# A change to a kernel

A Trainium2 kernel in raw Bass. Each change is traced through the code before it is run; then its result is given, and at the end why.

## The inputs

From the reference program:

~~~python
D_MODEL = 1024
BATCH = 1
SEQ = 256
DEPTH = 2
GRID_W = 64
CTX_LEN = 256
EPS = 1e-6
ROPE_THETA = 10000.0
Q_BLOCK = 128
FOURIER_WIDTH = D_MODEL // 4
FOURIER_GROUPS = 4
FOURIER_GROUP_DIM = FOURIER_WIDTH // FOURIER_GROUPS
DIFF_WIDTH = D_MODEL - FOURIER_WIDTH
DIFF_HEAD_DIM = 64
DIFF_V_DIM = 2 * DIFF_HEAD_DIM
DIFF_HEADS = DIFF_WIDTH // DIFF_V_DIM
IN_WIDTH_EVEN = 3 * DIFF_WIDTH + FOURIER_WIDTH
ATTN_SCALE = DIFF_HEAD_DIM ** -0.5
LAMBDA_STD = 0.1
CONV_WIDTH = 31
D_FF = -(-8 * D_MODEL // (3 * 256)) * 256
N_A_LAYERS = DEPTH // 2
N_B_LAYERS = DEPTH - N_A_LAYERS
D_RNN = D_MODEL
RG_HEADS = 4
RG_BLOCK = D_RNN // RG_HEADS
CONV_W = 4
RG_C = 8.0
HEAD_DIM = 128
N_HEADS = D_MODEL // HEAD_DIM
D_ATT = N_HEADS * HEAD_DIM
MOBA_BLOCK = 256
MOBA_TOPK = 3
Q_CHUNK = 16
NEG_INF = -1e30
_drawn_inputs = setup_inputs
def setup_inputs(seed=0):
    out = dict(first_inputs(seed))
    for name, value in second_inputs(seed + 1).items():
        if name != "x":
            out[name + "_2"] = value
    return out
def setup_inputs(seed=0):
    import zlib
    import numpy as np
    out = dict(_drawn_inputs(seed))
    spreads = {}
    factors = {'ev_lambda_q2': 8.0,
     'od_pw1_b': 8.0,
     'od_dw_b': 6.042,
     'od_ln_g': 3.55,
     'od_ln_b': 7.726,
     'od_pw2_b': 5.187,
     'norm_g_2': 5.685,
     'rg_conv_b_2': 7.574,
     'rg_b_a_2': 8.0,
     'rg_b_x_2': 8.0,
     'kv_norm_g_2': 8.0,
     'kv_mod_b_2': 8.0,
     'final_norm_g_2': 2.795}
    for name, (base, spread) in spreads.items():
        noise = np.random.default_rng([zlib.crc32(name.encode()), seed]).standard_normal(out[name].shape)
        drawn = base * np.exp(spread * noise) if base else spread * noise
        out[name] = jnp.asarray(drawn.astype(out[name].dtype))
    for name, factor in factors.items():
        out[name] = (out[name] * factor).astype(out[name].dtype)
    return out
~~~

## The kernel

This version passes the check below. Parts that the changes do not touch are left out, as marked.

~~~python
from contextlib import ExitStack
import concourse.bass as bass
from concourse import mybir
F32 = mybir.dt.float32
R32 = mybir.dt.float32r
BF16 = mybir.dt.bfloat16
ALU = mybir.AluOpType
ACT = mybir.ActivationFunctionType
AX_X = mybir.AxisListType.X
P = 128
D = 1024
KT = D // P
S = 256
NT = S // P
# ... lines 15 to 22 left out
RG_CONV = 4
# ... lines 24 to 32 left out
V_MOD0, V_KV, V_MOD1 = 12, 15, 17
JOBS = list(range(2, 20))
STAGES = [("in", 10), ("out", 4), ("ffn0", 3 * FCH), ("pw1", 8), ("pw2", 4), ("ffn1", 3 * FCH),
          ("rg_in", 8), ("rg_out", 4), ("kv", 8), ("att_in", 8), ("att_out", 4)]
BASE = {}
_n = 0
for _name, _count in STAGES:
    BASE[_name] = _n
    _n += _count
UNITS = _n
ROW_GROUPS = [
# ... lines 44 to 46 left out
    [("od_dw_b", 8), ("od_ln_g", 8), ("od_ln_b", 8), ("od_pw2_b", 8),
     ("rg_conv_b_2", 8), ("rg_b_a_2", 8), ("rg_b_x_2", 8), ("rg_lambda_2", 8), ("rg_conv_w_2", 32),
# ... lines 49 to 56 left out
WHOLE = {"ss": NT, "ms": 1, "rstd": 1, "xn": NT, "tr": 2 * KT, "full": KT, "hi": KT, "lo": KT}
SPLIT = {"full": KT, "hi": KT, "lo": KT}
TILED = {"ss": 2 * NT, "ms": NT, "rstd": NT, "xn": NT, "tr": NT * KT, "full": NT * KT, "hi": NT * KT, "lo": NT * KT}
# ... lines 60 to 62 left out
STEPS = [("n_x", WHOLE), ("n_ctx", WHOLE),
         ("sub", {"ss": 12, "ms": 1, "rstd": 1, "xn": NT, "tr": 2 * HEADS, "full": HEADS, "hi": HEADS, "lo": HEADS}),
# ... lines 65 to 67 left out
         ("n_rg", {**TILED, "ss": NT}), ("rg", SPLIT), ("rg_out", PRODUCT), ("n_kv", TILED), ("n_att", {"tr": 2 * KT, **SPLIT}),
         ("ao", {"tr": 2 * KT, "hi": KT, "lo": KT}), ("att_out", PRODUCT), ("n_last", RESCALED), ("last", GATED)]
STEPS_BEFORE = {}
_seen = {}
for _stage, _adds in STEPS:
    for _kind, _count in _adds.items():
        STEPS_BEFORE[_kind, _stage] = _seen.get(_kind, 0)
        _seen[_kind] = _seen.get(_kind, 0) + _count
# ... lines 76 to 82 stand in the diff
    return 4 if n < 4 else 4 + n % 2
def o_bank(n):
    return 5 if n < 4 else 6 + n % 2
def at(base, i=None, step=0):
    return base if i is None else i * step + base
def build(nc, t_in, out):
    with ExitStack() as ctx:
        sems = {}
        def sem(name):
            if name not in sems:
                sems[name] = ctx.enter_context(nc.semaphore(name))
            return sems[name]
        def seen(kind, stage, n):
            return sem(kind), STEPS_BEFORE[kind, stage] + n
        ARENA = 16512
        def place(name, shape, offset, dtype=F32):
            return nc.alloc_sbuf_tensor_at(name, shape, dtype, offset=ARENA + offset)
# ... lines 100 to 106 left out
        xT_hi = place("xT_hi", [P, KT, S], 164 * KB, R32)
        xT_lo = place("xT_lo", [P, KT, S], 172 * KB, R32)
# ... lines 109 to 113 left out
        SMALL = [200 * KB]
# ... lines 115 to 128 left out
        FOUR_G = SMALL[0]
        four_g = small("four_g", [P, 2, 2, P])
        tap_waves = place("tap_waves", [P, 320], FOUR_G)
        few_waves = place("few_waves", [P, NT, 64], FOUR_G + 1280)
# ... lines 133 to 139 left out
        rstd = small("rstd", [P, 12])
        neg_half = small("neg_half", [P, 12])
        lam_tmp = small("lam_tmp", [P, 8])
        mx = small("mx", [P, 2, 2])
        nb = small("nb", [P, 2, 2])
# ... lines 145 to 150 stand in the diff
        ada_rows = place("ada_rows", [P, 2, 512], BIG + 8 * KB)
        silu_pad = place("silu_pad", [P, KT, 32], BIG + 12 * KB)
        ada_sel = place("ada_sel", [P, 4], BIG + 13 * KB)
        ctx_junk = place("ctx_junk", [P, NT, D], BIG + 18 * KB)
        lam_in = place("lam_in", [P, 4, 64], BIG + 16 * KB)
# ... lines 156 to 199 left out
        RUP = S + RG_CONV - 1
        ru_pad = place("ru_pad", [P, KT, RUP], BIG)
        gT = place("gT", [P, KT, S], BIG + 9 * KB)
        rg_tok = place("rg_tok", [P, NT, 512], BIG + 17 * KB)
        uc = place("uc", [P, KT, S], BIG + 21 * KB)
        r_gate = place("r_gate", [P, KT, S], BIG + 29 * KB)
        i_gate = place("i_gate", [P, KT, S], BIG + 37 * KB)
        b_seq = place("b_seq", [P, KT, S], BIG)
        y_full = place("y_full", [P, KT, S], S1)
# ... lines 209 to 221 left out
        bank = [ctx.enter_context(nc.psum_tensor(f"bank{i}", [P, 512], F32)) for i in range(8)]
# ... lines 223 to 225 left out
        s_hi, s_lo, s_used = sem("w_hi"), sem("w_lo"), sem("w_used")
# ... lines 227 to 230 left out
        def pc(name, k=0, n=1):
            return pcol[:, COL[name] + k:COL[name] + k + n]
        def mc(v, k=0, n=KT):
            return mcol[:, v * KT + k:v * KT + k + n]
# ... lines 235 to 318 left out
        def _(pool):
# ... lines 320 to 378 left out
            for n in range(2 * NT):
                t, cols = n // 2, slice(512 * (n % 2), 512 * (n % 2) + 512)
                pool.tensor_tensor(x[:, t, cols], x[:, t, cols], bias_gate[:, cols], ALU.add).then_inc(sem("x_bias"), 1)
# ... lines 382 to 392 left out
            pow_tiles("n_rg")
            pool.wait_ge(sem("xres"), 16)
            pool.memset(ru_pad[:, :, 0:RG_CONV - 1], 0.0).then_inc(sem("ru_zero"), 1)
            for n, name in enumerate(("rg_w_a_2", "rg_w_x_2")):
# ... lines 397 to 405 stand in the diff
            load_job(16, mod[1], D, range(2))
            pow_tiles("n_kv")
            load_job(16, mod[1], D, range(2, 4))
            load_job(17, mod[1], 2 * D)
            pow_tiles("n_last")
        @block.scalar
        def _(act):
            def split_hi(u, i=None):
                if u >= UNITS:
                    return
                n = u + ADA0
                act.wait_ge(landed[n % N_LAND], at(32 * (n // N_LAND + 1), i, 32))
                if u >= N_SPLIT:
                    act.wait_ge(s_used, at(u - N_SPLIT + 1, i, 6))
                act.activation(w_hi[u % N_SPLIT][:, :], w_land[n % N_LAND][:, :], ACT.Copy).then_inc(s_hi, 1)
            def job_copy(q, i=None):
# ... lines 422 to 424 left out
                act.activation(job_rows[:, :], COLS[:, 256:512], ACT.Copy).then_inc(s_rows, 1)
# ... lines 426 to 437 left out
            def full_hi(stage, full, hi, ks=range(KT)):
                for n, k in enumerate(ks):
                    act.wait_ge(*seen("full", stage, n + 1))
                    act.activation(hi[:, k, :], full[:, k, :], ACT.Copy).then_inc(sem("hi"), 1)
            def tile_hi(stage, full, hi, unit, residual_steps=None):
                for n in range(NT * KT):
# ... lines 444 to 446 left out
                    if n == KT:
                        split_hi(unit)
                    act.wait_ge(*seen("full", stage, n + 1))
                    act.activation(hi[:, k, t * P:t * P + P], full[:, k, t * P:t * P + P], ACT.Copy).then_inc(sem("hi"), 1)
            def gate_copy(stage, dst=None, b=4):
                dst = gate if dst is None else dst
                act.wait_ge(*seen("gmm", stage, 1))
                for h in range(2):
                    act.activation(dst[:, 512 * h:512 * h + 512], bank[b + h][:, :], ACT.Copy).then_inc(sem("gate"), 1)
# ... lines 456 to 478 left out
            act.activation(silu_c[:, :, :], pcol[:, COL["c"]:COL["c"] + 24].rearrange("p (c k) -> p c k", c=3),
                           ACT.Silu).then_inc(sem("silu_c"), 1)
            act.wait_ge(sem("silu_zero"), 1)
            act.activation(silu_pad[:, :, 0:2], pcol[:, COL["c"]:COL["c"] + 16].rearrange("p (c k) -> p k c", c=2),
                           ACT.Silu).then_inc(sem("silu_pad"), 1)
# ... lines 484 to 495 left out
            act.activation(ada_rows[:, 0, :], bank[0][:, :], ACT.Copy).then_inc(sem("ada0_rows"), 1)
            act.wait_ge(sem("ada0_used"), ADA0)
            act.activation(ada_rows[:, 1, :], bank[1][:, :], ACT.Copy).then_inc(sem("ada0_rows"), 1)
# ... lines 499 to 502 left out
            def turn_copy(dst, h0, nh, tok):
# ... lines 504 to 506 left out
                act.activation(dst[:, h0:h0 + nh, tok:tok + P],
                               bank[(4, 6 if n < 8 else 5)[n % 2]][:, 0:nh * P].rearrange("p (h s) -> p h s", h=nh),
                               ACT.Copy).then_inc(sem("turn_out"), 1)
# ... lines 510 to 517 left out
            for c in range(5):
                if c == 2:
                    act.wait_ge(sem("lam_dot"), 2)
                    act.activation(lam_tmp[:, 2:4], lam_tmp[:, 0:2], ACT.Exp).then_inc(sem("lam_exp"), 1)
                    act.wait_ge(sem("sp_abs"), 1)
                    act.activation(sp_c[:, 1, :], sp_c[:, 0, :], ACT.Exp, scale=-1.0).then_inc(sem("sp_exp"), 1)
# ... lines 524 to 528 left out
                if c == 1:
                    act.wait_ge(sem("four_gmm"), 1)
                    act.activation(four_g[:, :, :, :].rearrange("p c f n -> p (c f n)"), bank[2][:, :], ACT.Copy).then_inc(sem("four_gs"), 1)
# ... lines 532 to 540 left out
                if c == 2:
                    act.wait_ge(s_used, 6)
                    for t in range(NT):
                        act.activation(k_ctx[:, t, :], bank[2 + t][:, :], ACT.Copy).then_inc(sem("in_act"), 1)
                if c == 3:
                    act.wait_ge(s_used, 8)
                    act.wait_ge(sem("turn"), 8)
                    for t in range(NT):
                        act.activation(k_ctx[:, t, 0:256], bank[2 + t][:, 0:256], ACT.Copy).then_inc(sem("in_act"), 1)
                        act.activation(v_tok[:, t, 0:256], bank[2 + t][:, 256:512], ACT.Copy).then_inc(sem("in_act"), 1)
            ITS = [(h, t) for h in range(HEADS) for t in range(NT)]
            def exps(n):
                for c in range(2):
# ... lines 554 to 556 left out
                    act.activation(prob[:, n % 2, c, :], bank[2 * (n % 2) + c][:, :], ACT.Exp, scale=0.125,
                                   bias=nb[:, n % 2, c:c + 1], accum_out=esum[:, n % 2, c:c + 1]).then_inc(sem("d_exp"), 1)
            def head_out(n):
# ... lines 560 to 562 left out
                act.activation(o, bank[o_bank(n)][:, 0:P], ACT.Copy, scale=rsum[:, n % 2, 0:1]).then_inc(sem("d_o"), 1)
# ... lines 564 to 568 left out
            def late_values(src):
                act.wait_ge(*((s_used, 10) if src == 0 else (sem("in_ctx"), 1)))
                for t in range(NT):
                    act.activation(v_tok[:, (NT if src == 0 else 0) + t, 256:768], bank[6 + t][:, :], ACT.Copy).then_inc(sem("in_act"), 1)
# ... lines 573 to 575 left out
            for n in range(len(ITS)):
# ... lines 577 to 581 left out
                act.activation(diffT[:, n % 2, :, :].rearrange("p k s -> p (k s)"), bank[turn_bank(n)][:, :], ACT.Copy).then_inc(sem("d_diffT"), 1)
# ... lines 583 to 589 left out
            for f in range(2):
                act.wait_ge(sem("four_ft"), f + 1)
                act.activation(ftT[:, f, :], bank[f][:, :], ACT.Copy).then_inc(sem("four_fts"), 1)
            full_hi("sub", o_full, xT_hi, range(HEADS))
            act.wait_ge(sem("four_y"), 1)
            for f in range(2):
                act.activation(xT_hi[:, HEADS + f, :], bank[6][:, 256 * f:256 * f + 256], ACT.Copy).then_inc(sem("four_hi"), 1)
# ... lines 597 to 610 left out
            def ffn(layer, loops, first_job):
# ... lines 612 to 614 left out
                def silu(c, u, i=None):
                    act.wait_ge(s_used, at(u + 2, i, 6))
                    for t in range(NT):
                        act.activation(silu_g[:, t, :], bank[t][:, 0:256], ACT.Silu).then_inc(sem("silu_g"), 1)
                def hidden_hi(c, i=None):
                    act.wait_ge(sem("h_turn"), at(off + c + 1, i, 2))
                    act.activation(hT_hi[:, :, :].rearrange("p k s -> p (k s)"), bank[6][:, :], ACT.Copy).then_inc(sem("hT_hi"), 1)
# ... lines 622 to 647 left out
            def spectrum_out(c):
                act.wait_ge(sem("spec_mm"), c + 1)
                dst = spec[:, c, :] if c < 4 else few_spec[:, :]
                act.activation(dst, bank[6 + c % 2][:, :], ACT.Copy).then_inc(sem("spec_out"), 1)
            def conv_out(k):
                act.wait_ge(sem("conv_mm"), 2 * (k // 2) + 2)
                act.activation(conv[:, k, :], bank[(6, 0, 1, 6)[k // 2]][:, 256 * (k % 2):256 * (k % 2) + 256], ACT.Identity,
                               bias=pc("od_dw_b", k)).then_inc(sem("conv_whole"), 1)
# ... lines 656 to 658 left out
            for c in range(4):
                if c > 0:
                    split_hi(BASE["pw1"] + 2 * c + 2)
                split_hi(BASE["pw1"] + 2 * c + 3)
# ... lines 663 to 668 left out
                for t in range(NT):
                    act.wait_ge(sem("pw1_ag"), 2 * c + t + 1)
                    act.activation(ag_tok[:, t, 256:512], ag_tok[:, t, 256:512], ACT.Sigmoid).then_inc(sem("pw1_sig"), 1)
# ... lines 672 to 676 left out
            for k in range(KT):
                act.wait_ge(sem("ln_norm"), k + 1)
                act.activation(xfull[:, k, :], csq[:, k, :], ACT.Silu, scale=pc("od_ln_g", k),
                               bias=pc("od_ln_b", k)).then_inc(sem("full"), 1)
                act.wait_ge(*seen("full", "ln", k + 1))
                act.activation(xT_hi[:, k, :], xfull[:, k, :], ACT.Copy).then_inc(sem("hi"), 1)
# ... lines 683 to 691 left out
            tile_hi("n_rg", xfull, xT_hi, BASE["rg_in"] + 2)
            base = BASE["rg_in"]
            def rg_rows(c):
                act.wait_ge(s_used, base + 2 * c + 2)
                if c >= 1:
                    act.wait_ge(sem("rg_in_turn"), c)
                for t in range(NT):
                    act.activation(rg_tok[:, t, :], bank[2 * (c % 2) + t][:, :], ACT.Copy).then_inc(sem("rg_in_tok"), 1)
            def rg_turned(c, func=ACT.Copy):
                act.wait_ge(sem("rg_in_turn"), c + 1)
                for g in range(2):
                    k = 4 * (c % 2) + 2 * g
                    dst = ru_pad[:, k:k + 2, RG_CONV - 1:RUP] if c < 2 else gT[:, k:k + 2, :]
                    act.activation(dst, bank[4 + g][:, :].rearrange("p (k s) -> p k s", k=2), func).then_inc(sem("rg_turned"), 1)
            def rg_sigmoids(g):
                n, h = RG_GROUPS[g]
# ... lines 708 to 716 stand in the diff
                        act.wait_ge(sem("rg_sig"), rg_sigs(0, k))
                        act.activation(b_seq[:, k, :], r_gate[:, k, :], ACT.Tanh, scale=sp_c[:, 7, k:k + 1]).then_inc(sem("rg_th"), 1)
            split_hi(base + 3)
            rg_rows(0)
            act.wait_ge(sem("ru_zero"), 1)
            rg_turned(0)
            split_hi(base + 4)
            split_hi(base + 5)
            rg_rows(1)
            job_copy(15)
            rg_turned(1)
            split_hi(base + 6)
            act.wait_ge(sem("sp_done"), 1)
# ... lines 730 to 755 stand in the diff
                if c > 0 or stage == "att_in":
                    split_hi(BASE[stage] + 2 * c + 2)
                split_hi(BASE[stage] + 2 * c + 3)
                if (stage, c) in (("kv", 2), ("att_in", 1)):
                    job_copy(16 if stage == "kv" else 17)
                act.wait_ge(s_used, BASE[stage] + 2 * c + 2)
                for t in range(NT):
                    if c < 2:
                        if c == 1:
                            act.wait_ge(sem(f"{stage}_turn"), t + 1)
                        act.activation(a_tok[:, t, :], bank[2 * (c % 2) + t][:, :], ACT.Copy).then_inc(sem(f"{stage}_tok"), 1)
                    else:
                        func = ACT.Copy if stage == "kv" else ACT.Silu
                        act.activation(dst[:, t, 512 * (c - 2):512 * (c - 2) + 512], bank[2 * (c % 2) + t][:, :],
                                       func).then_inc(sem(f"{stage}_rows"), 1)
            for stage, dst, turned_dst in (("kv", av, akT), ("att_in", ag, aqT)):
                if stage == "att_in":
                    full_hi("n_att", kv_full, xT_hi)
                for c in range(4 if stage == "kv" else 2):
                    copies(stage, c, dst)
                    if c < 2:
                        for t in range(NT):
                            n = 2 * c + t
                            act.wait_ge(sem(f"{stage}_turn"), n + 1)
                            act.activation(turned_dst[:, 4 * c:4 * c + 4, t * P:t * P + P],
                                           bank[4 + n % 2][:, :].rearrange("p (h s) -> p h s", h=4),
                                           ACT.Copy).then_inc(sem(f"{stage}_turned"), 1)
            A_ITS = [(h, t) for h in range(A_HEADS) for t in range(NT)]
            base = BASE["att_in"]
            def a_exp(n):
# ... lines 786 to 790 left out
                act.activation(ap_[:, n % 2, 0:keys], bank[2 + n % 2][:, 0:keys], ACT.Exp, scale=float(P) ** -0.5,
                               bias=nb[:, n % 2, 0:1], accum_out=esum[:, n % 2, 0:1]).then_inc(sem("a_exp"), 1)
            def gate_rows(c):
                act.wait_ge(s_used, base + 2 * c + 2)
                for t in range(NT):
                    act.activation(ag[:, t, 512 * (c - 2):512 * (c - 2) + 512], bank[t][:, :], ACT.Copy).then_inc(sem("att_in_rows"), 1)
            split_hi(base + 6)
            a_exp(0)
            for n, (h, t) in enumerate(A_ITS):
# ... lines 800 to 804 left out
                act.activation(apT[:, n % 2, 0:t + 1, :].rearrange("p k s -> p (k s)"),
                               bank[4 + n % 2][:, 0:(t + 1) * P], ACT.Copy).then_inc(sem("a_apT"), 1)
# ... lines 807 to 817 left out
            for c in range(2):
                for t in range(NT):
                    part = ag[:, t, 512 * c:512 * c + 512]
                    act.activation(part, part, ACT.Silu).then_inc(sem("ag_silu"), 1)
            for k in range(KT):
                act.wait_ge(*seen("tr", "ao", 4 * (k // 2) + 4))
                act.activation(xT_hi[:, k, :], bank[4 + k // 2][:, 256 * (k % 2):256 * (k % 2) + 256], ACT.Copy).then_inc(sem("hi"), 1)
# ... lines 825 to 827 left out
        def _(dve):
            count = [0]
            def link(ins):
                count[0] += 1
                ins.then_inc(sem("dve_chain"), 1)
                dve.wait_ge(sem("dve_chain"), count[0])
# ... lines 834 to 856 left out
            def job_cols(q, i=None):
                v = JOBS[q]
                dve.wait_ge(*((s_sums, q + 1) if q < 3 else (s_red, at(q - 2, i, 1))))
                if i is None:
                    dst, bias = mcol[:, v * KT:v * KT + KT], pcol[:, v * KT + (32 if v >= V_MOD0 else 0):][:, 0:KT]
                else:
                    dst = mcol[:, bass.ds(i * KT + v * KT, KT)]
                    bias = pcol[:, bass.ds(i * KT + (v * KT + (32 if v >= V_MOD0 else 0)), KT)]
                if q < 3:
                    dve.tensor_tensor(dst, COLS[:, 0:KT], bias, ALU.add).then_inc(s_cols, 1)
                    return
                turned = COLS[:, 0:256].rearrange("p (b g r) -> p g b r", b=2, g=4)[:, :, :, 0]
                dve.tensor_tensor(dst.rearrange("p (g b) -> p g b", g=4), turned, bias.rearrange("p (g b) -> p g b", g=4),
                                  ALU.add).then_inc(s_cols, 1)
            def norm_stats(stage, src, dst, n=NT, width=D):
                dve.wait_ge(*seen("ss", stage, n))
                dve.tensor_scalar(ms[:, 0:n], ss[:, 0:n], 1.0 / width, EPS, ALU.mult, ALU.add).then_inc(sem("ms"), 1)
                dve.wait_ge(*seen("rstd", stage, 1))
                if dst is not None:
                    for t in range(NT):
                        dve.tensor_scalar(dst[:, t, :], src[:, t, :], rstd[:, t:t + 1], None, ALU.mult).then_inc(sem("xn"), 1)
            def mod_cols(g, v_scale):
                link(dve.scalar_tensor_tensor(out=a_col[:, :], in0=mc(v_scale), scalar=1.0, in1=g, op0=ALU.add, op1=ALU.mult))
            def full_lo(stage, full, hi, lo, banks, a, b, ks=range(KT), turns=2 * KT, whole=False):
                if whole:
                    dve.wait_ge(*seen("tr", stage, turns))
                def low(n):
                    dve.wait_ge(*seen("hi", stage, n + 1))
                    dve.tensor_tensor(lo[:, ks[n], :], full[:, ks[n], :], hi[:, ks[n], :].bitcast(F32),
                                      ALU.subtract).then_inc(sem("lo"), 1)
                for n, k in enumerate(ks):
# ... lines 888 to 894 left out
                    ins.then_inc(sem("full"), 1)
# ... lines 896 to 898 left out
            def gate_diag(stage, col, dst=None):
                g = (gate if dst is None else dst)[:, :].rearrange("p (k f) -> p k f", k=KT)
                dve.tensor_tensor(g, ident[:, :].unsqueeze(1).broadcast_to([P, KT, P]),
                                  col.unsqueeze(2).broadcast_to([P, KT, P]), ALU.mult).then_inc(sem("diag"), 1)
            parts_done = [0]
            def residual(c, t, b, wait):
# ... lines 905 to 909 left out
                dve.tensor_tensor(x[:, t, cols], x[:, t, cols], part, ALU.add).then_inc(sem("xres"), 1)
            def tile_mean(stage, t, squares):
                dve.wait_ge(*seen("ss", stage, squares))
                mean_sq = ms[:, t:t + 1]
                if stage == "n_rg":
                    dve.tensor_scalar(mean_sq, ss[:, t:t + 1], 1.0 / D, EPS, ALU.mult, ALU.add).then_inc(sem("ms"), 1)
                else:
                    link(dve.tensor_tensor(mean_sq, ss[:, 2 * t:2 * t + 1], ss[:, 2 * t + 1:2 * t + 2], ALU.add))
                    dve.tensor_scalar(mean_sq, mean_sq, 1.0 / D, EPS, ALU.mult, ALU.add).then_inc(sem("ms"), 1)
# ... lines 919 to 921 left out
            def tile_operand(stage, full, hi, lo, shift, banks, between, unit, squares=2 * NT):
                def low(n):
                    t, k = n // KT, n % KT
                    cols = slice(t * P, t * P + P)
                    dve.wait_ge(*seen("hi", stage, n + 1))
                    dve.tensor_tensor(lo[:, k, cols], full[:, k, cols], hi[:, k, cols].bitcast(F32),
                                      ALU.subtract).then_inc(sem("lo"), 1)
                for n in range(NT * KT):
# ... lines 930 to 941 left out
                    dve.tensor_scalar(full[:, k, t * P:t * P + P], bank[banks[t][k // 4]][:, P * (k % 4):P * (k % 4) + P],
                                      a_col[:, k:k + 1], mc(shift, k, 1), ALU.mult, ALU.add).then_inc(sem("full"), 1)
# ... lines 944 to 952 left out
            dve.tensor_tensor(ada_sel[:, :].rearrange("p (h c) -> p h c", h=2), by_group[:, 0, :, 0:2], by_group[:, 1, :, 0:2],
                              ALU.add).then_inc(sem("ada_sel"), 1)
# ... lines 955 to 961 left out
            for n, dst in enumerate((mcol[:, 0:2 * KT], mcol_ctx[:, :])):
                dve.tensor_tensor(dst.rearrange("p (v h b) -> p v h b", v=2, h=2), turned[:, :, :, :, n], bias0,
                                  ALU.add).then_inc(sem("ada0_cols"), 1)
# ... lines 965 to 971 left out
            def lambda_dots():
                rows_turned(2, bank[3])
                dve.wait_ge(sem("lam_in"), 64)
                for n in range(2):
                    dve.tensor_tensor_reduce(lam_junk[:, n, :], lam_in[:, 2 * n, :], lam_in[:, 2 * n + 1, :], 1.0, 0.0,
                                             ALU.mult, ALU.add, lam_tmp[:, n:n + 1]).then_inc(sem("lam_dot"), 1)
# ... lines 978 to 980 left out
                dve.scalar_tensor_tensor(out=sp_c[:, 0, :], in0=sp_c[:, 2, :], scalar=2.0, in1=lam,
                                         op0=ALU.mult, op1=ALU.add).then_inc(sem("sp_abs"), 1)
            def softplus_lambda():
# ... lines 984 to 998 left out
                dve.tensor_scalar(sp_c[:, 7, :], sp_c[:, 5, :], -RG_C, None, ALU.mult).then_inc(sem("sp_done"), 1)
# ... lines 1000 to 1010 left out
            def rotate(src, t, n):
# ... lines 1012 to 1022 left out
                dve.tensor_tensor(o4[:, :, 1, :], s4[:, :, 0, :], c4[:, :, 1, :], ALU.add).then_inc(sem("rot"), 1)
            plan = [((s_used, 2), 0, 512, 0), ((s_used, 4), 2, 256, 2), ((sem("in_lat"), 1), 0, 512, 4),
# ... lines 1025 to 1061 left out
            for n, (h, t) in enumerate(ITS):
# ... lines 1063 to 1072 left out
                dve.scalar_tensor_tensor(out=diff[:, b, :], in0=prob[:, b, 1, :], scalar=rsum[:, b, 1:2],
                                         in1=prob[:, b, 0, :], op0=ALU.mult, op1=ALU.add).then_inc(sem("d_diff"), 1)
# ... lines 1075 to 1094 left out
            for f in range(2):
                dve.tensor_tensor(xT_lo[:, HEADS + f, :], bank[6][:, 256 * f:256 * f + 256],
                                  xT_hi[:, HEADS + f, :].bitcast(F32), ALU.subtract).then_inc(sem("four_lo"), 1)
# ... lines 1098 to 1184 left out
            def glu(c):
                dve.wait_ge(s_used, BASE["pw1"] + 2 * c + 2)
                if c >= 1:
                    dve.wait_ge(sem("pw1_u"), 2 * c)
                for t in range(NT):
                    dve.tensor_tensor(ag_tok[:, t, :], bank[2 * (c % 2) + t][:, :], pw1_bias[:, c, :], ALU.add).then_inc(sem("pw1_ag"), 1)
# ... lines 1191 to 1194 left out
            def times_taps(c):
# ... lines 1196 to 1208 left out
                dve.tensor_tensor(z_im[:, cols], cross[:, 0:256], cross[:, 256:512], ALU.add).then_inc(sem("conv_z"), 1)
            def few_times_taps(n, rows, after):
# ... lines 1211 to 1214 left out
                dve.tensor_tensor(few_z[rows, :], prod[rows, 0:256], prod[rows, 256:512], ALU.add).then_inc(sem("conv_few_z"), 1)
# ... lines 1216 to 1237 left out
            link(dve.tensor_scalar(mean[:, :], bank[4][:, 0:S], 1.0 / D, None, ALU.mult))
# ... lines 1239 to 1244 left out
            dve.tensor_scalar(ms[:, 0:NT], bank[4][:, 0:S].rearrange("p (t s) -> p t s", t=NT)[:, :, 0], 1.0 / D, EPS,
                              ALU.mult, ALU.add).then_inc(sem("ms"), 1)
# ... lines 1247 to 1253 left out
            for k in range(KT):
                dve.wait_ge(*seen("hi", "ln", k + 1))
                dve.tensor_tensor(xT_lo[:, k, :], xfull[:, k, :], xT_hi[:, k, :].bitcast(F32),
                                  ALU.subtract).then_inc(sem("lo"), 1)
            gate_diag("pw2", mc(8))
            link(dve.tensor_tensor(b_col[:, :], mc(8), pc("od_pw2_b", 0, KT), ALU.mult))
# ... lines 1260 to 1262 left out
            mod_cols(pc("ffn_norm_g", KT, KT), 10)
# ... lines 1264 to 1271 left out
                dve.wait_ge(*seen("xn", "n_final", t + 1))
                dve.tensor_tensor(x[:, t, :], xn[:, t, :], bias_gate[:, :], ALU.mult).then_inc(sem("x_final"), 1)
            tile_mean("n_rg", 0, 1)
            dve.wait_ge(sem("x_final"), NT)
# ... lines 1276 to 1281 stand in the diff
                dve.wait_ge(sem("rg_b"), k + 1)
                dve.tensor_tensor_scan(uc[:, k, :], r_gate[:, k, :], i_gate[:, k, :], 0.0, ALU.mult,
                                       ALU.add).then_inc(sem("rg_h"), 1)
            for c in range(2):
# ... lines 1286 to 1291 left out
                dve.wait_ge(sem("rg_turned"), 2 * c + 2)
                for tap in range(RG_CONV):
                    w = COL["rg_conv_w_2"] + tap * KT
                    for e in range(4):
                        k = 4 * c + e
                        src = ru_pad[:, k, tap:tap + S]
                        if tap == 0:
                            ins = dve.tensor_scalar(uc[:, k, :], src, pcol[:, w + k:w + k + 1], pc("rg_conv_b_2", k),
                                                    ALU.mult, ALU.add)
                        else:
                            dve.wait_ge(sem("rg_conv"), 4 * (RG_CONV * c + tap - 1) + e + 1)
                            ins = dve.scalar_tensor_tensor(out=uc[:, k, :], in0=src, scalar=pcol[:, w + k:w + k + 1],
                                                           in1=uc[:, k, :], op0=ALU.mult, op1=ALU.add)
                        ins.then_inc(sem("rg_conv"), 1)
# ... lines 1306 to 1339 stand in the diff
            for stage in ("kv", "att_in"):
                if stage == "att_in":
                    job_cols(16)
                    dve.wait_ge(s_cols, 17)
                    mod_cols(pc("norm_g_2", KT, KT), V_MOD1 + 1)
                    dve.wait_ge(s_used, BASE["att_in"])
                    full_lo("n_att", kv_full, xT_hi, xT_lo, bank[2:6], lambda k: a_col[:, k:k + 1],
                            lambda k: mc(V_MOD1, k, 1))
# ... lines 1348 to 1358 left out
            def a_max(n):
# ... lines 1360 to 1363 left out
                link(dve.reduce_max(mx[:, b, 0:1], bank[2 + b][:, 0:keys], AX_X))
# ... lines 1365 to 1374 left out
            for n in range(len(A_ITS)):
# ... lines 1376 to 1380 left out
                link(dve.reciprocal(rsum[:, n % 2, 0:1], esum[:, n % 2, 0:1]))
# ... lines 1382 to 1392 left out
            for k in range(KT):
                dve.wait_ge(*seen("hi", "ao", k + 1))
                dve.tensor_tensor(xT_lo[:, k, :], bank[4 + k // 2][:, 256 * (k % 2):256 * (k % 2) + 256],
                                  xT_hi[:, k, :].bitcast(F32), ALU.subtract).then_inc(sem("lo"), 1)
# ... lines 1397 to 1408 left out
        def _(pe):
            def three(dst, hi, lo, whi, wlo, start, stop):
                pe.matmul(dst, hi, whi, start=start, stop=False)
                pe.matmul(dst, hi, wlo, start=False, stop=False)
                return pe.matmul(dst, lo, whi, start=False, stop=stop)
            def unit_wait(u, i=None):
                pe.wait_ge(s_lo, at(u + 1, i, 6))
            def half(u, j, hi, lo, banks, last=None, ready=None, ts=range(NT), ks=range(4), part=False):
                wh = w_hi[u % N_SPLIT][:, :].rearrange("p (k n) -> p k n", k=4)
                wl = w_lo[u % N_SPLIT][:, :].rearrange("p (k n) -> p k n", k=4)
                for t in ts:
                    for k in ks:
                        if ready is not None and ADDS[ready]["lo"] == NT * KT:
                            pe.wait_ge(*seen("lo", ready, KT * t + 4 * j + k + 1))
                        elif ready is not None and t == 0:
                            pe.wait_ge(*seen("lo", ready, min(4 * j + k + 1, ADDS[ready]["lo"])))
                        kt = 4 * j + k
                        ins = three(banks[t][:, :], hi[:, kt, t * P:t * P + P], lo[:, kt, t * P:t * P + P],
                                    wh[:, k, :], wl[:, k, :], kt == 0, kt == KT - 1)
                    if part and j == 1 and t == 0:
                        ins.then_inc(sem("part"), 1)
                if last is not None:
                    ins.then_inc(last, 1)
                return ins
            def turn_norm(stage, src, banks):
                pe.wait_ge(*seen("xn", stage, NT))
                for k in range(KT):
                    for t in range(NT):
                        pe.transpose(banks[k // 2][:, 256 * (k % 2) + t * P:256 * (k % 2) + t * P + P],
                                     src[:, t, k * P:k * P + P], ident[:, :]).then_inc(sem("tr"), 1)
            def turn_tile(stage, t, banks):
                pe.wait_ge(*seen("xn", stage, t + 1))
                for k in range(KT):
                    pe.transpose(bank[banks[t][k // 4]][:, P * (k % 4):P * (k % 4) + P],
                                 xn[:, t, k * P:k * P + P], ident[:, :]).then_inc(sem("tr"), 1)
            def first_chunk(stage, u, banks, turned=False):
                if not turned:
                    turn_tile(stage, 0, banks)
                for j in range(2):
                    unit_wait(u + j)
                    half(u + j, j, xT_hi, xT_lo, bank[0:2], None, stage, (0,))
                turn_tile(stage, 1, banks)
                for j in range(2):
                    half(u + j, j, xT_hi, xT_lo, bank[0:2], s_used, stage, (1,))
            def gate_mm(stage, src=None, b=4):
                src = gate if src is None else src
                pe.wait_ge(*seen("diag", stage, 1))
                for h in range(2):
                    ins = pe.matmul(bank[b + h][:, :], ones[:, :], src[:, 512 * h:512 * h + 512], start=True, stop=True)
# ... lines 1458 to 1463 stand in the diff
                    if stage == "pw2":
                        gate_mm("pw2b", bias_gate, 6)
                    if stage == "att_out":
                        gate_mm("last", last_gate, 6)
# ... lines 1468 to 1490 left out
            def turn_rows(g, dst):
                pe.wait_ge(sem(f"prow{g}"), 16 * len(ROW_GROUPS[g]))
                n = sum(k for _, k in ROW_GROUPS[g])
                pe.transpose(dst[:, 0:n], prow[0:n, g, :], ident[0:n, 0:n]).then_inc(sem("prow_tr"), 1)
# ... lines 1495 to 1539 left out
            for c in range(4):
                for side, (event, b) in enumerate(events[c]):
                    for name, n in bank_read[event]:
                        pe.wait_ge(sem(name), n)
                    for j in range(2):
                        u = 2 * c + j
                        if side == 0:
                            unit_wait(u)
                        hi, lo = (xT_hi, xT_lo) if side == 0 else (ctxT_hi, ctxT_lo)
# ... lines 1549 to 1554 left out
                    if c == 1:
                        pe.wait_ge(*seen("full", "n_ctx", KT))
# ... lines 1557 to 1604 left out
            def late_value_products(src, j, ts=range(NT)):
                u = 8 + j
                unit_wait(u)
                hi, lo = (xT_hi, xT_lo) if src == 0 else (ctxT_hi, ctxT_lo)
# ... lines 1609 to 1655 left out
            def dense(stage, n_chunks, ready=None, after=None, before=None, parts=True, job=(), turn_banks=None,
                      norm_after=None, mid=None, within=None):
                for c in range(n_chunks):
# ... lines 1659 to 1661 left out
                    banks = bank[2 * (c % 2):2 * (c % 2) + 2]
                    if c == 0 and turn_banks is not None:
                        first_chunk(ready, u, turn_banks, turn_banks == AFTER_DENSE)
                    elif c == 1 and parts and n_chunks == 2:
                        for t in range(NT):
                            for j in range(2):
                                if t == 0:
                                    unit_wait(u + j)
                                last = s_used if t == 1 else None
                                if (t, j) != (1, 1) or norm_after is None:
                                    half(u + j, j, xT_hi, xT_lo, banks, last, None, (t,), part=True)
                                else:
                                    half(u + 1, 1, xT_hi, xT_lo, banks, None, None, (1,), (0, 1))
                                    turn_tile(norm_after, 0, AFTER_DENSE)
                                    half(u + 1, 1, xT_hi, xT_lo, banks, last, None, (1,), (2, 3))
# ... lines 1677 to 1683 stand in the diff
                            if within is not None:
                                within(c, j)
                            if (c, j) == job[:2]:
                                job_sums(job[2])
                            if job and (c, j) == (job[0], 1):
# ... lines 1689 to 1692 left out
            def ffn(layer, loops, first_job):
                base = BASE[f"ffn{layer}"]
                off = layer * FCH
                def up(c, u, i=None):
                    for j in range(2):
                        unit_wait(u + j, i)
                        half(u + j, j, xT_hi, xT_lo, bank[0:2], s_used)
                def down(c, u, i=None, last=False):
                    unit_wait(u, i)
# ... lines 1702 to 1713 left out
                    ins.then_inc(s_used, 1)
# ... lines 1715 to 1800 left out
            def from_waves(c):
# ... lines 1802 to 1808 left out
                for e in range(2):
                    dst = bank[(6, 0, 1, 6)[c]][:, 256 * e:256 * e + 256]
                    cols = slice(256 * c + P * e, 256 * c + P * e + P)
                    pe.matmul(dst, z_re[:, cols], back[:, 0, :], start=True, stop=False)
                    pe.matmul(dst, z_im[:, cols], back[:, 1, :], start=False, stop=False)
                    pe.matmul(dst, few_z[r, P * e:P * e + P], back[r, 2, :], start=False, stop=True).then_inc(sem("conv_mm"), 1)
# ... lines 1815 to 1853 left out
            ins.then_inc(sem("ln_var_tr"), 1)
            pe.wait_ge(sem("ln_diag"), 2)
            pe.matmul(bank[5][:, 0:S], ones[:, :], rln[:, :], start=True, stop=True).then_inc(sem("ln_row_mm"), 1)
            dense("pw2", 2, "ln", mid=gate_mid("pw2"), norm_after="n_ffn1")
# ... lines 1858 to 1864 stand in the diff
                pe.wait_ge(sem("rg_conv"), RG_CONV * 4 * (h // 2 + 1))
                for e in range(2):
                    for k in range(2):
                        ins = pe.matmul(bank[6 + g % 2][:, 256 * e:256 * e + 256], rg_w[n][:, h, k, P * e:P * e + P],
                                        uc[:, 2 * h + k, :], start=k == 0, stop=k == 1)
                ins.then_inc(sem("rg_gates"), 1)
            def rg_free(c):
                pe.wait_ge(sem("rg_turned"), 2 * c)
            for c in range(4):
                if c == 0:
                    first_chunk("n_rg", BASE["rg_in"], AFTER_FFN)
                for j in range(2 if c else 0):
                    u = BASE["rg_in"] + 2 * c + j
                    unit_wait(u)
                    for t in range(NT):
                        half(u, j, xT_hi, xT_lo, bank[2 * (c % 2):2 * (c % 2) + 2], s_used if t == 1 else None,
                             None, (t,))
                        for g in {(2, 0, 1): (2, 3), (2, 1, 0): (4, 5), (2, 1, 1): (6, 7)}.get((c, j, t), ()):
# ... lines 1883 to 1896 stand in the diff
                def after(c):
                    if c >= 2:
                        return
                    for t in range(NT):
# ... lines 1901 to 1951 left out
            def gate_group(g):
# ... lines 1953 to 1958 left out
                if g % 4 == 0:
                    unit_wait(u)
# ... lines 1961 to 2040 left out
~~~

## The check

Each version is built for the chip and then run in the instruction-level simulator with its race detector on. The run must end, and the outputs must be finite and agree with the reference within bounds. A version can fail by a data race, a semaphore race, a deadlock, NaN or inf, wrong values, a read of memory that it has not written, or a refusal by the build. The simulator fills memory that was never written with NaN and refuses most reads of bytes that still belong to an earlier tile.

## Change 1, to the kernel above

~~~diff
--- before.py
+++ after.py
@@ -76,7 +76,7 @@
 ADDS = dict(STEPS)
 AFTER_DENSE = ((4, 5), (2, 3))
 AFTER_FFN = ((2, 4), (3, 5))
-RG_GROUPS = [(0, 0), (0, 1), (1, 0), (1, 1), (0, 2), (0, 3), (1, 2), (1, 3)]
+RG_GROUPS = [(0, 0), (0, 1), (0, 2), (0, 3), (1, 0), (1, 1), (1, 2), (1, 3)]
 def rg_sigs(n, k):
     return 2 * RG_GROUPS.index((n, k // 2)) + k % 2 + 1
 def turn_bank(n):
@@ -145,6 +145,7 @@
         esum = small("esum", [P, 2, 2])
         rsum = small("rsum", [P, 2, 2])
         sp_c = small("sp_c", [P, 8, KT])
+        half_bias = place("half_bias", [P, KT], FOUR_G)
         prow = place("prow", [P, 3, P], 112 * KB)
         ctx_x = place("ctx_x", [P, NT, D], BIG)
         ctx_full = place("ctx_full", [P, KT, S], BIG)
@@ -397,9 +398,6 @@
                 pool.wait_ge(s_step, 8 * 16 - 2 + 2 * n)
                 pool.dma_start(rg_w[n][:, :, :, :], t_in[name][0].rearrange("h (k p) j -> p h k j", p=P)).then_inc(sem(f"rg_w{n}"), 16)
             for k in range(KT):
-                pool.wait_ge(sem("rg_sig"), rg_sigs(1, k))
-                pool.tensor_tensor(i_gate[:, k, :], i_gate[:, k, :], uc[:, k, :], ALU.mult).then_inc(sem("rg_iu"), 1)
-            for k in range(0, KT, 2):
                 pool.wait_ge(sem("rg_a"), k + 1)
                 pool.tensor_tensor(y_full[:, k, :], r_gate[:, k, :], r_gate[:, k, :], ALU.mult).then_inc(sem("rg_a2"), 1)
             pool.wait_ge(sem("rg_gates"), len(RG_GROUPS))
@@ -708,9 +706,12 @@
                 act.wait_ge(sem("rg_gates"), g + 1)
                 for e in range(2):
                     k = 2 * h + e
-                    dst, b = ((r_gate, "rg_b_a_2"), (i_gate, "rg_b_x_2"))[n]
-                    act.activation(dst[:, k, :], bank[6 + g % 2][:, 256 * e:256 * e + 256], ACT.Sigmoid,
-                                   bias=pc(b, k)).then_inc(sem("rg_sig"), 1)
+                    src = bank[6 + g % 2][:, 256 * e:256 * e + 256]
+                    if n == 0:
+                        ins = act.activation(r_gate[:, k, :], src, ACT.Sigmoid, bias=pc("rg_b_a_2", k))
+                    else:
+                        ins = act.activation(i_gate[:, k, :], src, ACT.Tanh, scale=0.5, bias=half_bias[:, k:k + 1])
+                    ins.then_inc(sem("rg_sig"), 1)
                 if n == 0:
                     act.wait_ge(sem("rg_conv"), RG_CONV * 4 * (h // 2 + 1))
                     for k in (2 * h, 2 * h + 1):
@@ -730,26 +731,30 @@
             rg_sigmoids(0)
             rg_sigmoids(1)
             split_hi(base + 7)
-            for g in range(2, 6):
+            for g in range(2, 4):
                 rg_sigmoids(g)
+            for k in range(KT):
+                act.wait_ge(sem("rg_th"), k + 1)
+                act.activation(r_gate[:, k, :], r_gate[:, k, :], ACT.Exp, scale=sp_c[:, 7, k:k + 1]).then_inc(sem("rg_a"), 1)
+            act.wait_ge(sem("half_bias"), 1)
+            rg_sigmoids(4)
+            rg_sigmoids(5)
             rg_rows(2)
             rg_sigmoids(6)
             rg_sigmoids(7)
-            rg_turned(2)
-            for k in range(KT):
-                act.wait_ge(sem("rg_th"), k + 1)
-                act.activation(r_gate[:, k, :], r_gate[:, k, :], ACT.Exp, scale=sp_c[:, 7, k:k + 1]).then_inc(sem("rg_a"), 1)
             split_hi(base + 8)
             for k in range(KT):
                 act.wait_ge(sem("rg_m"), k + 1)
-                act.activation(b_seq[:, k, :], b_seq[:, k, :], ACT.Sqrt, scale=-1.0).then_inc(sem("rg_sqrt"), 1)
+                act.activation(b_seq[:, k, :], b_seq[:, k, :], ACT.Sqrt, scale=-0.25).then_inc(sem("rg_sqrt"), 1)
+            rg_turned(2, ACT.Silu)
+            act.wait_ge(s_used, base + 7)
+            full_hi("rg", y_full, xT_hi, range(4))
+            split_hi(base + 9)
             rg_rows(3)
-            act.wait_ge(sem("rg_turned"), 6)
-            for k in range(0, 4, 2):
-                act.activation(gT[:, k:k + 2, :], gT[:, k:k + 2, :], ACT.Silu).then_inc(sem("rg_g"), 1)
             rg_turned(3, ACT.Silu)
-            split_hi(base + 9)
-            full_hi("rg", y_full, xT_hi)
+            for k in range(4, KT):
+                act.wait_ge(*seen("full", "rg", k + 1))
+                act.activation(xT_hi[:, k, :], y_full[:, k, :], ACT.Copy).then_inc(sem("hi"), 1)
             dense_out("rg_out", "n_kv", 16)
             tile_hi("n_kv", kv_full, xT_hi, BASE["kv"] + 2, 16)
             def copies(stage, c, dst):
@@ -1276,6 +1281,7 @@
             tile_normed("n_rg", 0)
             mod_cols(pc("norm_g_2", 0, KT), V_MOD0 + 1)
             tile_operand("n_rg", xfull, xT_hi, xT_lo, V_MOD0, AFTER_FFN, (), BASE["rg_in"] + 2, NT)
+            dve.tensor_scalar(half_bias[:, :], pc("rg_b_x_2", 0, KT), 0.5, None, ALU.mult).then_inc(sem("half_bias"), 1)
             dve.wait_ge(sem("ru_zero"), 1)
             base = BASE["rg_in"]
             def rg_scan(k):
@@ -1306,34 +1312,40 @@
             split_lo(base + 6)
             split_lo(base + 7)
             for k in range(KT):
-                if k % 2 == 0:
-                    dve.wait_ge(sem("rg_a2"), k // 2 + 1)
-                else:
-                    dve.wait_ge(sem("rg_a"), k + 1)
-                    link(dve.tensor_tensor(y_full[:, k, :], r_gate[:, k, :], r_gate[:, k, :], ALU.mult))
+                dve.wait_ge(sem("rg_a2"), k + 1)
                 dve.scalar_tensor_tensor(out=b_seq[:, k, :], in0=y_full[:, k, :], scalar=1.0, in1=b_seq[:, k, :],
                                          op0=ALU.add, op1=ALU.mult).then_inc(sem("rg_m"), 1)
+            for k in range(KT):
+                dve.wait_ge(sem("rg_sig"), rg_sigs(1, k))
+                dve.scalar_tensor_tensor(out=i_gate[:, k, :], in0=i_gate[:, k, :], scalar=1.0, in1=uc[:, k, :],
+                                         op0=ALU.add, op1=ALU.mult).then_inc(sem("rg_iu"), 1)
             split_lo(base + 8)
-            dve.wait_ge(sem("rg_iu"), KT)
-            for k in range(KT):
-                dve.wait_ge(sem("rg_sqrt"), k + 1)
-                dve.tensor_tensor(i_gate[:, k, :], i_gate[:, k, :], b_seq[:, k, :], ALU.mult).then_inc(sem("rg_b"), 1)
-                if k >= 1:
-                    rg_scan(k - 1)
-            rg_scan(KT - 1)
             def rg_low(k):
                 dve.wait_ge(*seen("hi", "rg", k + 1))
                 dve.tensor_tensor(xT_lo[:, k, :], y_full[:, k, :], xT_hi[:, k, :].bitcast(F32),
                                   ALU.subtract).then_inc(sem("lo"), 1)
-            for k in range(KT):
-                dve.wait_ge(sem("rg_h"), k + 1)
-                dve.wait_ge(*((sem("rg_g"), k // 2 + 1) if k < 4 else (sem("rg_turned"), 7 + (k - 4) // 2)))
-                dve.tensor_tensor(y_full[:, k, :], uc[:, k, :], gT[:, k, :], ALU.mult).then_inc(sem("full"), 1)
-                if k >= 1:
-                    rg_low(k - 1)
-            rg_low(KT - 1)
+            def rg_states(ks):
+                for k in ks:
+                    dve.wait_ge(sem("rg_sqrt"), k + 1)
+                    dve.wait_ge(sem("rg_iu"), k + 1)
+                    dve.tensor_tensor(i_gate[:, k, :], i_gate[:, k, :], b_seq[:, k, :], ALU.mult).then_inc(sem("rg_b"), 1)
+                    if k > ks[0]:
+                        rg_scan(k - 1)
+                rg_scan(ks[-1])
+            def rg_outputs(ks):
+                for k in ks:
+                    dve.wait_ge(sem("rg_h"), k + 1)
+                    dve.wait_ge(sem("rg_turned"), 5 + k // 2)
+                    dve.tensor_tensor(y_full[:, k, :], uc[:, k, :], gT[:, k, :], ALU.mult).then_inc(sem("full"), 1)
+                    if k > ks[0]:
+                        rg_low(k - 1)
+                rg_low(ks[-1])
+            rg_states(range(4))
+            rg_outputs(range(4))
+            gate_diag("rg_out", mc(V_MOD0 + 2))
+            rg_states(range(4, KT))
             split_lo(base + 9)
-            gate_diag("rg_out", mc(V_MOD0 + 2))
+            rg_outputs(range(4, KT))
             mod_cols(pc("kv_norm_g_2", 0, KT), V_KV + 1)
             left = dense_residual("rg_out", "n_kv")
             tile_operand("n_kv", kv_full, xT_hi, xT_lo, V_KV, AFTER_DENSE, left, BASE["kv"] + 2)
@@ -1458,6 +1470,8 @@
                 ins.then_inc(sem("gmm"), 1)
             def gate_mid(stage):
                 def mid():
+                    if stage == "rg_out":
+                        pe.wait_ge(sem("rg_turned"), 8)
                     gate_mm(stage)
                     if stage == "out":
                         pe.wait_ge(sem("four_lo"), 2)
@@ -1677,7 +1691,8 @@
                     else:
                         for j in range(2):
                             unit_wait(u + j)
-                            half(u + j, j, xT_hi, xT_lo, banks, s_used, ready if c == 0 else None,
+                            begun = (stage, c, j) == ("rg_out", 0, 0)
+                            half(u + j, j, xT_hi, xT_lo, banks, s_used, ready if c == 0 else None, range(begun, NT),
                                  part=parts and n_chunks == 2)
                             if (c, j) == (0, 0) and mid is not None:
                                 mid()
@@ -1858,7 +1873,7 @@
             ffn(1, [(10, 5)], 10)
             def rg_gate_mm(g):
                 n, h = RG_GROUPS[g]
-                if g in (0, 2):
+                if g in (0, 4):
                     pe.wait_ge(sem(f"rg_w{n}"), 16)
                 if g >= 2:
                     pe.wait_ge(sem("rg_sig"), 2 * (g - 1))
@@ -1883,14 +1898,15 @@
                             rg_gate_mm(g)
                     if (c, j) == (1, 1):
                         job_sums(15)
+                if c == 3:
+                    unit_wait(BASE["rg_out"])
+                    half(BASE["rg_out"], 0, xT_hi, xT_lo, bank[0:2], None, "rg", (0,))
                 turn_pair("rg_in", rg_tok, rg_free)(c)
                 if c == 1:
                     job_turn(15)
                     pe.wait_ge(s_cols, 16)
                     rg_gate_mm(0)
                     rg_gate_mm(1)
-            pe.wait_ge(sem("rg_in_tok"), 8)
-            pe.wait_ge(sem("rg_turned"), 8)
             pe.wait_ge(sem("rg_sig"), 2 * KT)
             dense("rg_out", 2, "rg", mid=gate_mid("rg_out"), norm_after="n_kv")
             def attn_after(stage):
~~~

### Trace

1. Hunks in order.
- RG_GROUPS: four r groups first, then four i groups (banks 6/7, `rg_gates`, `rg_sig`).
- `half_bias`: [P,8] F32, 32 bytes at FOUR_G.
- Pool: loses the i*u products and now squares all eight k (`rg_a2`).
- `rg_sigmoids`: the i gate becomes Tanh with scale 0.5 and the half bias.
- ACT order: Exp moves before groups 4-7, Sqrt scale is -0.25, Silu goes into `rg_turned(2)`, and `full_hi` is split 4+4 with a new wait `s_used >= base+7`.
- DVE: writes half_bias; `rg_m` for every k waits `rg_a2`; `rg_iu` moves to DVE; states and outputs run in two halves; `gate_diag` sits between them.
- PE: `gate_mid` gains a `rg_turned` wait, dense skips t=0 of unit (0,0), the weight wait moves to g in (0,4), half of rg_out's first unit runs inside c=3, and two waits before dense go.

2. Algebra. With L = log a, `b_seq` holds tanh(L), and (a²+1)·tanh(L) = a²-1. Sqrt with -0.25 gives 0.5·sqrt(1-a²). The i gate is (1+tanh((z+b)/2))·u = 2·sigmoid(z+b)·u. The product is unchanged. `half_bias` is 0.5·pc("rg_b_x_2", 0, KT), and column k is the one used. The values agree.

3. half_bias bytes. It overlays `four_g` and the first 32 bytes of `tap_waves`. four_g belongs to layer 0, and tap_waves by name to the layer-1 convolution, though its readers are left out. DVE writes it after `tile_operand("n_rg")`, past the conv, ln, pw2 and ffn1 results that DVE itself consumed. ACT reads it only after `act.wait_ge(sem("half_bias"), 1)`. No live reader is visible.

4. Gate groups on PE. g=0,1 follow c=1. Groups 2,3 are now (0,2),(0,3) and need `rg_conv >= 32` at (2,0,1), earlier than before. Can DVE reach 32? The second conv half waits `rg_turned >= 4`, from ACT `rg_turned(1)`, fed by PE's c=1 turn, already issued. Units base+4/5 are needed by PE; the printed `split_lo(base + 6)` follows both conv halves, so the earlier splits precede it. No cycle.
Bank reuse: g waits `rg_sig >= 2(g-1)`. g=2 waits 2, g=4 waits 6, g=7 waits 12, each covering group g-2. Weights: g=0 waits rg_w0 and g=4 rg_w1, the first use of each.

5. ACT against PE in c=2. ACT runs sigmoids 2,3, eight Exps, sigmoids 4,5, `rg_rows(2)`, then 6,7. Groups 4,5 issue before t=1 of unit base+5 and need rg_sig 6 and 8, both given by groups 0-3. `rg_rows(2)` needs s_used base+6, incremented after those groups and before 6,7. Groups 6,7 need 10 and 12, from sigmoids 4,5. It advances.

6. b_seq over ru_pad. Row k of ru_pad starts at 1036k and b_seq's at 1024k. h=1 writes through byte 4096 while row 4 starts at 4144; its wait is `rg_conv >= 16`. h=2 writes 4096..6144, touching rows 3-5, under `rg_conv >= 32`. The early tanh does not overtake the convolution.

7. Exp and the squares. Exp k waits `rg_th >= k+1`; the r groups run in order h=0..3, so count and index match. Pool waits `rg_a >= k+1` before reading r_gate and writing y_full. DVE waits `rg_a2 >= k+1`, which carries Exp and tanh ordering to it for b_seq and r_gate. The direct odd-k `rg_a` wait that was removed is therefore covered. Pool's first y_full write can now come before sigmoids 4-7. S1's other tenants are left out, so only the known users can be ordered.

8. rg_iu on DVE. `rg_sigs(1,k)` = 9+k: 9 for k=0, 13 for k=4, 16 for k=7. Those waits imply the i-group matmuls finished reading uc. The scan writes uc[k] after `rg_b`, itself after `rg_iu >= k+1` in `rg_states`, so the read of uc by the product is complete. The Trainium skill's VectorE page warns that same-engine read-after-write is unsafe without a semaphore; here `rg_iu`, `rg_b` and `rg_h` are each waited. Pool's dropped `rg_iu` increments leave DVE as sole producer.

9. Overwriting xT_hi/xT_lo while c=3 runs. Unit base+6 (j=0) reads kt 0..3, base+7 reads 4..7. ACT waits s_used base+7, meaning base+6 is complete, before writing k=0..3. The k=4..7 copies follow `rg_rows(3)`, which waits base+8. DVE's low writes wait `hi`, so they inherit this. Disjoint and ordered.

10. The early half in PE c=3. It waits s_lo base+9 and lo 1..4, then writes bank 0 with start at kt 0. `rg_rows(2)` read bank 0 before the hi copies that produced lo, so the bank is free. Cycle? lo 4 needs hi 4, full 4, gT 0..3 via `rg_turned` 5 and 6, all from `rg_turned(2)`, fed by the c=2 turn. `split_hi(base+9)`, `rg_rows(3)` and the c=3 turn come later on ACT. DVE's `split_lo(base+8)` precedes `rg_states`, and its hi half precedes the Sqrt loop. No loop.
Then `split_hi(base+9)` needs s_used base+10-N_SPLIT; s_used stands at base+8, enough for any N_SPLIT of two or more. N_SPLIT itself is left out.

11. Dense resumption. `range(True, 2)` gives t=1 only: bank 1 starts at kt 0, s_used increments once. No lo wait occurs for t=1, but PE already waited lo 4. j=1 runs both t and waits lo 5..8; bank 0 continues with start False. Only banks 1, 4 and 5 are touched between, so bank 0's written-bits survive.

12. Removed PE waits. `rg_in_tok >= 8` protected banks 2,3 for dense c=1. Dense (0,1) waits lo 8, which follows ACT's k=7 hi copy, issued after `rg_rows(3)` and after `rg_turned(3)`; full 7,8 on DVE needs `rg_turned` 8, produced after the turn of those rows. Covered. `rg_turned >= 8` protected banks 4,5; `gate_mid` restores it before `gate_mm`. ACT can supply it, because the c=3 turn precedes dense. Banks 6,7 keep `rg_sig >= 2*KT`.

13. DVE second half. `rg_outputs(range(4, KT))` waits `rg_turned` 7 then 8, matching k=4..5 and 6..7; rg_low waits hi 5..8. `gate_diag` is earlier than before; diag count order is unchanged, and gate's address is left out. The final DVE outputs do not block PE's c=3 turn. y_full writes follow `rg_m` through the Sqrt wait.

14. Forecast. The riskiest access is the overwrite of xT_hi k 0..3 during c=3, closed by `act.wait_ge(s_used, base + 7)`; next is the bank 4/5 gate product, closed by `rg_turned >= 8`. The remaining doubt is unseen overlays of S1 and `gate`. No printed line shows a fault, so a pass is expected.

Verdict before the run: it passes the check (chance of passing: 86 in 100).

### Result

The version passed the check. It also gave the right result on a Trainium2 chip.

## Why change 1 passed

A near version failed with a data race:

~~~text
RaceCondition: Single-core race (core 0)
WRITE(xT_hi_64) without proper synchronization with prior op READ(xT_hi_64) which is PE instruction #3174, but this WRITE is only synchronized with PE instructions through #3172.
Prior Instruction I-6484 :  PE Matmult out=[dt.float32@bank2_set:[[512, 128], [1, 512]]] in=[dt.float32r@w_lo2_60_set:[[2048, 128], [1, 512]], dt.float32r@xT_hi_64_set:[[2048, 128], [1, 128]]] start_tensor_calc=False stop_tensor_calc=False tile_size=(128, 128) tile_position=(0, 0) 
[cut]
~~~

From that version to this one:

~~~diff
--- before.py
+++ after.py
@@ -748,4 +748,5 @@
                 act.activation(b_seq[:, k, :], b_seq[:, k, :], ACT.Sqrt, scale=-0.25).then_inc(sem("rg_sqrt"), 1)
             rg_turned(2, ACT.Silu)
+            act.wait_ge(s_used, base + 7)
             full_hi("rg", y_full, xT_hi, range(4))
             split_hi(base + 9)
~~~

The risky point is the early refill of `xT_hi`. `full_hi("rg", y_full, xT_hi, range(4))` now runs before `rg_rows(3)`, while PE may still be reading k 0..3 for rg_in's c=3 unit `base + 6`.

What the copies otherwise wait on, `full` and through it `rg_h` and `rg_turned` 5 and 6, reaches only PE's c=2 turn. That turn is issued before the c=3 matmuls.

`act.wait_ge(s_used, base + 7)` closes it. Each unit raises `s_used` once, on its t=1 half, so the value means unit `base + 6` is finished. Unit `base + 7` reads only k 4..7. Those copies come after `rg_rows(3)`, which waits `base + 8`.

The near version lacks only that wait. The message reports a `WRITE(xT_hi_64)` ordered with PE through #3172 against a read by #3174, a matmul into `bank2`, which c=3 uses for t=0. The pair is likely the k=0 copy and the first products of `base + 6`; the message does not name the writer.

The kernel before the change made all eight copies after `rg_turned(3)` and `rg_rows(3)`, which covered c=3. The rule comes from the message and from the Trainium skill's overview: engines are ordered only by semaphores.

The trace in hindsight. The forecast was right. Step 9 decided it: it took the overwrite of k 0..3 during c=3 as the danger and closed it with `s_used` at `base + 7`, the line the near version lacks. Step 14 ranked it the riskiest access.

The recounted values hold: `rg_sigs(1,k)` = 9+k, the group waits 2, 6 and 12, rows of 1036 against 1024 bytes, and lo waits 1..4 then 5..8.

Steps 3, 7 and 13 left the tenants of FOUR_G, S1 and `gate` open, and step 10 assumed `N_SPLIT` of two or more; those lines are left out. The run raised no race or deadlock there.

To carry over. When a copy that refills a matmul operand is moved ahead of the last consumer's evacuation, trace which PE instruction its remaining waits actually reach, and, if that comes before the last read of those slices, require a wait that covers the last unit that reads them, such as one on its completion count.
